# A change to a kernel

A Trainium2 kernel in raw Bass. Each change is traced through the code before it is run; then its result is given, and at the end why.

## The inputs

From the reference program:

~~~python
D_MODEL = 1024
BATCH = 1
SEQ = 1024
DEPTH = 1
DEC_BATCH = 8
DEC_SEQ = 8
PAST_LEN = 2048
PAGE_SIZE = 128
HEAD_DIM = 64
N_HEADS = 8
N_KV_HEADS = 2
ATTN_WIDTH = N_HEADS * HEAD_DIM
KV_WIDTH = N_KV_HEADS * HEAD_DIM
ROPE_DIM = HEAD_DIM // 4
ROPE_THETA = 500000.0
IDX_HEADS = 8
IDX_DIM = 64
TOPK_MAX = 256
QBLK = 128
POOL_WIDTH = D_MODEL - ATTN_WIDTH
POOL_WINDOWS = (2, 4, 8, 16)
POOL_GROUP = POOL_WIDTH // len(POOL_WINDOWS)
POOL_STATE = max(POOL_WINDOWS) - 1
MIX_WIDTH = POOL_WIDTH + ATTN_WIDTH
IN_SPLITS = (POOL_WIDTH, ATTN_WIDTH, KV_WIDTH, KV_WIDTH, IDX_HEADS * IDX_DIM, IDX_DIM, IDX_HEADS)
IN_WIDTH = POOL_WIDTH + ATTN_WIDTH + 2 * KV_WIDTH + IDX_HEADS * IDX_DIM + IDX_DIM + IDX_HEADS
N_GROUPS = 4
EXPERTS_PER_GROUP = 8
N_EXPERTS = N_GROUPS * EXPERTS_PER_GROUP
EXPERT_TOPK = 2
EXPERT_HIDDEN = 256
MOE_BLOCK = 128
NORM_EPS = 1e-6
kernel_name = 'hybrid_pool_dsa_hmoe_step'
_drawn_inputs = setup_inputs
def setup_inputs(seed: int = 0) -> dict:
    key = jax.random.key(seed)
    ks = jax.random.split(key, 24)
    n_pages = PAST_LEN // PAGE_SIZE
    n_pool = (DEC_BATCH * n_pages * 5) // 4
    f32 = jnp.float32
    nrm = lambda k, shape, s: jax.random.normal(k, shape, f32) * s
    page_table = jax.random.permutation(ks[6], n_pool)[:DEC_BATCH * n_pages].reshape(DEC_BATCH, n_pages).astype(jnp.int32)
    return {
        'x_prompt': nrm(ks[0], (BATCH, SEQ, D_MODEL), 1.0),
        'x_sample': nrm(ks[1], (DEC_BATCH, DEC_SEQ, D_MODEL), 1.0),
        'cache_k': nrm(ks[2], (DEPTH, n_pool, PAGE_SIZE, N_KV_HEADS, HEAD_DIM), 1.0),
        'cache_v': nrm(ks[3], (DEPTH, n_pool, PAGE_SIZE, N_KV_HEADS, HEAD_DIM), 1.0),
        'cache_idx_k': nrm(ks[4], (DEPTH, n_pool, PAGE_SIZE, IDX_DIM), 1.0),
        'state_pool': nrm(ks[5], (DEPTH, DEC_BATCH, POOL_STATE, POOL_WIDTH), 1.0),
        'page_table': page_table,
        'norm_mix_g': 1.0 + nrm(ks[7], (DEPTH, D_MODEL), 0.05),
        'w_in': nrm(ks[8], (DEPTH, D_MODEL, IN_WIDTH), D_MODEL ** -0.5),
        'pool_w': nrm(ks[9], (DEPTH, len(POOL_WINDOWS), POOL_GROUP, POOL_GROUP), POOL_GROUP ** -0.5),
        'pool_scale': 1.0 + nrm(ks[10], (DEPTH, POOL_WIDTH), 0.1),
        'w_out': nrm(ks[11], (DEPTH, MIX_WIDTH, D_MODEL), MIX_WIDTH ** -0.5),
        'norm_ffn_g': 1.0 + nrm(ks[12], (DEPTH, D_MODEL), 0.05),
        'router_group_w': nrm(ks[13], (DEPTH, D_MODEL, N_GROUPS), D_MODEL ** -0.5),
        'router_group_b': nrm(ks[14], (DEPTH, N_GROUPS), 0.01),
        'router_expert_w': nrm(ks[15], (DEPTH, D_MODEL, N_EXPERTS), D_MODEL ** -0.5),
        'router_expert_b': nrm(ks[16], (DEPTH, N_EXPERTS), 0.01),
        'expert_w_gate': nrm(ks[17], (DEPTH, N_EXPERTS, D_MODEL, EXPERT_HIDDEN), D_MODEL ** -0.5),
        'expert_w_up': nrm(ks[18], (DEPTH, N_EXPERTS, D_MODEL, EXPERT_HIDDEN), D_MODEL ** -0.5),
        'expert_w_down': nrm(ks[19], (DEPTH, N_EXPERTS, EXPERT_HIDDEN, D_MODEL), EXPERT_HIDDEN ** -0.5),
        'final_norm_g': 1.0 + nrm(ks[20], (D_MODEL,), 0.05),
    }
def setup_inputs(seed=0):
    import zlib
    import numpy as np
    out = dict(_drawn_inputs(seed))
    spreads = {}
    factors = {'router_group_b': 3.865, 'router_expert_b': 3.827}
    for name, (base, spread) in spreads.items():
        noise = np.random.default_rng([zlib.crc32(name.encode()), seed]).standard_normal(out[name].shape)
        drawn = base * np.exp(spread * noise) if base else spread * noise
        out[name] = __import__('jax').numpy.asarray(drawn.astype(out[name].dtype))
    for name, factor in factors.items():
        out[name] = (out[name] * factor).astype(out[name].dtype)
    return out
~~~

## The kernel

This version passes the check below. Parts that the changes do not touch are left out, as marked.

~~~python
from contextlib import ExitStack
import numpy as np
import concourse.bass as bass
from concourse import mybir
F32 = mybir.dt.float32
BF16 = mybir.dt.bfloat16
U32 = mybir.dt.uint32
I32 = mybir.dt.int32
ALU = mybir.AluOpType
ACT = mybir.ActivationFunctionType
AX = mybir.AxisListType
P = 128
D = 1024
KC = D // P
SEQ = 1024
NT = SEQ // P
SB, ST = 8, 8
SR = SB * ST
NTOK = SEQ + SR
TILES = NT + 1
PAST, PAGE = 2048, 128
NPG = PAST // PAGE
SLOTS = PAST // P
LS = PAST + ST
HLS = PAST // 2 + ST
# ... lines 26 to 28 left out
TOPK = 256
NIN = 1864
CU, CQ, CK, CV, CQI, CKI, CWI = 0, 512, 1024, 1152, 1280, 1792, 1856
WINDOWS = (2, 4, 8, 16)
HALO = 15
NG, EPG = 4, 8
NE = NG * EPG
HID = 256
CAP = 96
OVB = 2 * NTOK // CAP
# ... lines 39 to 44 left out
COARSE = 18
FINE = ITERS + 2 - COARSE
# ... lines 47 to 49 left out
PER_GROUP = NE // 4
ROUNDS = 24
# ... lines 52 to 56 left out
UT = BLK + HALO
NKI = 2 * NKV * HD + HD + NH
ORDER = [NT] + list(range(NT))
ASKING = [7, 6, 5, 4, 3, 2, NT]
NEAR, FAR = (2, 3, 4), (5, 6, 7)
CC = {}
_at = 0
for _n, _w in (("ident", P), ("eps", 1), ("z", 1), ("dmask", P), ("tri", P), ("ones", P), ("cos", TILES * ROPE), ("sin", TILES * ROPE),
               ("pinv", 4 * 16), ("iota", NE), ("slot", CAP), ("tailmask", ST), ("diag", ST), ("tokid", TILES), ("pad", 1), ("padd", 1), ("steps", COARSE), ("enough", 3), ("pmod", 1)):
    CC[_n] = (_at, _at + _w)
    _at += _w
NCONST = _at
FIRST = CC["dmask"][0]
def constants():
    c = np.zeros((P, NCONST), np.float32)
    def put(name, a):
        lo, hi = CC[name]
        a = np.asarray(a, np.float32)
        c[:a.shape[0], lo:hi] = a.reshape(a.shape[0], -1)
    r = np.arange(P)
    put("ident", np.eye(P))
    put("dmask", np.where(r[None, :] <= r[:, None], 0.0, -BIG))
    put("tri", (r[:, None] < r[None, :]))
    put("ones", np.ones((P, P)))
# ... lines 81 to 84 left out
    pos[NT, :SR] = PAST + np.arange(SR) % ST
    ang = (pos[:, :, None] * inv).astype(np.float32)
    co, si = np.cos(ang), np.sin(ang)
    put("cos", np.concatenate([co, co], -1).transpose(1, 0, 2))
    put("sin", np.concatenate([-si, si], -1).transpose(1, 0, 2))
    put("pinv", np.tile(np.stack([1.0 / np.minimum(np.arange(16) + 1, w) for w in WINDOWS]).reshape(1, -1), (P, 1)))
    put("iota", np.tile(np.arange(NE)[None], (P, 1)))
    put("slot", np.tile(np.arange(CAP)[None], (P, 1)))
    rs = np.arange(SR)
    put("tailmask", np.where(np.arange(ST)[None] <= (rs % ST)[:, None], 0.0, -BIG))
    put("diag", ((r % ST)[:, None] == np.arange(ST)[None]))
    tok = np.arange(TILES)[None] * P + r[:, None]
    put("tokid", np.minimum(tok, NTOK - 1) + 1)
    put("pad", NTOK + 1 + r[:, None])
    put("padd", NTOK + 1 + CAP + (r[:, None] % 32))
    put("pmod", (r % (P // NPG))[:, None])
    put("eps", np.full((P, 1), EPS))
    put("steps", np.tile(-(2.0 ** -(np.arange(COARSE) + 1))[None], (P, 1)))
    put("enough", np.tile(P * (np.array([2, 3, 4]) + 1) - 2 * TOPK + 0.5, (P, 1)))
    s = np.zeros((SR, SB, NH, ST), np.float32)
    for b in range(SB):
        for t in range(ST):
# ... lines 107 to 116 stand in the diff
            pool_w, pool_scale, w_out, norm_ffn_g, router_group_w, router_group_b, router_expert_w,
            router_expert_b, expert_w_gate, expert_w_up, expert_w_down, final_norm_g, const_table, head_select,
            y_prompt, y_sample, k_prompt, v_prompt, idx_k_prompt, pool_prompt,
            k_sample, v_sample, idx_k_sample, pool_sample):
    ctx = ExitStack()
    with ctx:
# ... lines 123 to 125 left out
        mem = ctx.enter_context(nc.sbuf_tensor("mem", [P, TOTAL], F32))
        ps = ctx.enter_context(nc.psum_tensor("ps", [P, 8, 512], F32))
        at = [0]
        def cut(n, shape=None, dt=F32):
# ... lines 130 to 142 left out
        gb = cut(D)
        psc = cut(4)
        early = at[0]
        kT = cut(NTOK)
        q_at = at[0]
        qT = cut(4 * NTOK, (4, NTOK))
        kiT = cut(NTOK)
        V = cut(TILES * P, (TILES, P))
        mix_at = at[0]
        mixP = cut(4 * NTOK, (4, NTOK))
# ... lines 153 to 163 left out
        QD = cut(SB * P, (SB, 2, NH, ST))
        Ztwice = mem[:, mix_at:mix_at + 1024].rearrange("p (h a d) -> p h a d", h=NH, a=2)
        QB = cut(SB * SR, (SB, 2, GH, ST))
        persistent = at[0]
        w2 = cut(KC * CK, (KC, CK))
        xnT = cut(KC * NTOK, (KC, NTOK))
# ... lines 170 to 178 left out
        rounds = cut(3 * COARSE, (3, COARSE))
# ... lines 180 to 188 left out
        uS = cut(4 * SB * (ST + HALO), (4, SB, ST + HALO))
# ... lines 190 to 196 left out
        WD = cut(SB * (P + ST))
        assert at[0] <= sign_at
        at[0] = mix_at
        xb = cut(3 * D, (3, D))
# ... lines 201 to 204 left out
        wout = cut(8 * D, (8, D))
# ... lines 206 to 222 left out
        hb = cut(2 * D, (2, D))
        x2 = cut(2 * D, (2, D))
        x2T = cut(D, (KC, P))
# ... lines 226 to 254 left out
        slot_sum, slot_pad = mixP[0:CAP, 3, 320:320 + NE], mixP[0:CAP, 3, 352:352 + NE]
# ... lines 256 to 263 left out
        zrow = mem[:, sc_at + 3 * SLOTS * P:sc_at + 3 * SLOTS * P + P]
        Vnew = mem[0:ST, spare_at:spare_at + SB * P].rearrange("t (b n) -> t b n", b=SB)
        assert at[0] <= TOTAL
        at[0] = early
        rows_at = TOTAL - 12 * D
        wgu, wdn = [], []
        at[0] = persistent + 1400
        xg = cut(2 * D, (2, D))
# ... lines 272 to 276 left out
        sixth_at = fifth_at + 2 * KC * HID + 2 * D
        for start, end in ((q_at, mix_at), (mask_at_word, rl_end), (rows_at, rows_at + 6 * D), (rows_at + 6 * D, TOTAL),
# ... lines 279 to 281 left out
            wdn.append(cut(2 * D, (2, D)))
            assert at[0] <= end
        at[0] = mask_at_word + 6 * D
# ... lines 285 to 287 left out
        wdn.append(cut(2 * D, (2, D)))
        assert at[0] <= rows_at
        at[0] = fifth_at
        hc = cut(TILES * D, (TILES, D))
        sq = xg[:, 0, 0:D // 2].bitcast(BF16)
        at[0] = mix_at
        ob = cut(2 * D, (2, D))
# ... lines 295 to 297 left out
        def const(name, rows=P):
            lo, hi = CC[name]
            return con[0:rows, lo:hi]
# ... lines 301 to 353 left out
        lists = rcut(3 * 3 * ROUNDS // 3)
        shared_list = rcut(3 * ROUNDS // 3)
# ... lines 356 to 363 left out
            return ps[0:r, b, 0:n]
        def rowsof(ap, i):
            return ap[0][i * P:(i + 1) * P] if i < NT else ap[1]
        x_rows = (x_prompt[0], x_sample.rearrange("b t d -> (b t) d"))
        k_rows = (k_prompt[0, 0].rearrange("t g d -> t (g d)"), k_sample[0].rearrange("b t g d -> (b t) (g d)"))
        v_rows = (v_prompt[0, 0].rearrange("t g d -> t (g d)"), v_sample[0].rearrange("b t g d -> (b t) (g d)"))
        ik_rows = (idx_k_prompt[0, 0], idx_k_sample[0].rearrange("b t d -> (b t) d"))
        y_rows = (y_prompt[0], y_sample.rearrange("b t d -> (b t) d"))
        h_dram = nc.dram_tensor("h_rows", (NTOK + P, D), F32, kind="Internal").ap()
        xn_dram = nc.dram_tensor("xn_rows", (NTOK, D), F32, kind="Internal").ap()
        w_dram = nc.dram_tensor("index_weights", (SR, NH), F32, kind="Internal").ap()
        slot_dram = nc.dram_tensor("slot_tokens", (NBLK * CAP + 2 * NTOK, 8), I32, kind="Internal").ap()
        w_in_k = w_in[0].rearrange("(p c) n -> p c n", c=KC)
        gate_k = expert_w_gate[0].rearrange("e (p c) n -> e p c n", c=KC)
        up_k = expert_w_up[0].rearrange("e (p c) n -> e p c n", c=KC)
        down_k = expert_w_down[0].rearrange("e (c p) n -> e p c n", c=2)
        SPP = PAGE // SLOTS
# ... lines 381 to 386 left out
        order = [("T0", ("x", 0)), ("T1", ("x", 0))]
# ... lines 388 to 569 left out
        toki_ready, zrow_ready, pads_cleared, slots_cleared, dest_ready = sem("toki_ready"), sem("zeros_ready"), sem("padding_rows_cleared"), sem("slots_cleared"), sem("dest_ready")
# ... lines 571 to 576 left out
        xg_in, eo_out = ([sem(f"{n}{s}") for s in range(2)] for n in ("xg_in", "eo_out"))
        xT_filled, xT_emptied = [sem(f"xT_filled{c}") for c in range(2)], [sem(f"xT_emptied{c}") for c in range(2)]
# ... lines 579 to 598 left out
        def dyn(ap, e):
            return ap[e] if isinstance(e, int) else ap[bass.ds(e, 1)].rearrange("a p c n -> (a p) c n")
# ... lines 601 to 604 left out
        def of_round(t, kind, rows_=slice(0, P)):
            n = 24 * (t % 3) + 8 * kind + t // 3
            col = lists[rows_, n:n + 1]
            return col if kind == 2 else col.bitcast(U32)
# ... lines 609 to 614 left out
        def _(sp):
# ... lines 616 to 631 left out
            sp.dma_start(pool_sample[0, :, 0:HALO - ST, :], state_pool[0, :, ST:HALO, :]).then_inc(state_out, 16)
# ... lines 633 to 642 left out
            for a in range(2):
                for h in range(NH):
                    sp.dma_start(wsc[a * SR + h * ST:a * SR + (h + 1) * ST, :], w_dram.rearrange("(b t) h -> h t b", t=ST)[h],
# ... lines 646 to 662 left out
            def tail(i):
                s, r = i % 2, rows(i)
                summed(sp, i)
                if i == NT:
                    sp.dma_start(rowsof_dram(h_dram, i).rearrange("t (q n) -> t q n", q=4), hbS).then_inc(h_out[s], 16)
                else:
                    sp.dma_start(rowsof_dram(h_dram, i), hb[0:r, s, :]).then_inc(h_out[s], 16)
                sp.wait_ge(x2_ready, i + 1)
                sp.dma_start(rowsof_dram(xn_dram, i), x2[0:r, s, :]).then_inc(x2_out[s], 16)
# ... lines 672 to 676 left out
                if i == NT:
                    sp.dma_start(hbS, rowsof(x_rows, i).rearrange("t (q n) -> t q n", q=4)).then_inc(xr_in[s], 16)
                else:
                    sp.dma_start(hb[0:r, s, :], rowsof(x_rows, i)).then_inc(xr_in[s], 16)
            residual(0)
            residual(1)
            sp.wait_ge(zrow_ready, 1)
            sp.dma_start(h_dram[NTOK:NTOK + P].rearrange("p (c n) -> p c n", n=P),
                         zrow.unsqueeze(1).broadcast_to([P, D // P, P])).then_inc(pads_cleared, 16)
            for i in range(NT):
                tail(i)
                if i + 2 < NT or i == NT - 2:
                    residual(i + 2)
            def weights(e, w):
                for half, src in ((0, gate_k), (1, up_k)):
                    sp.dma_start(wgu[w][:, half], dyn(src, e)).then_inc(we_in[w], 16)
# ... lines 693 to 705 left out
            for r in range(3):
                sp.dma_start(lists[CAP:P, 24 * r:24 * (r + 1)], shared_list[32 * r:32 * (r + 1), :]).then_inc(lists_in, 16)
            sp.wait_ge(phase2, 4)
            tiles_out(sp, h_out, TILES)
            sp.wait_ge(xg_in[0], rows_landed(0))
# ... lines 711 to 722 left out
            with sp.If(some > 0):
                with sp.Fori(0, OVB) as j:
                    sp.wait_ge(ov_pe, j * 3 + 3)
                    e = sp.value_load(ovb[0:1, bass.ds(j, 1)], min_val=0, max_val=NE - 1)
# ... lines 727 to 733 left out
            for s in range(2):
                sp.wait_ge(eo_out[s], 16 * (ROUNDS // 2))
            for i in range(TILES):
                if i >= OQ:
                    sp.wait_ge(hc_in[i % OQ], 16 * (i // OQ))
                sp.dma_start(hc[0:rows(i), i, :], rowsof_dram(h_dram, i)).then_inc(hc_in[i % OQ], 16)
# ... lines 740 to 745 left out
        def _(pool):
            steps = [0]
            def link(ins):
                steps[0] += 1
                ins.then_inc(pool_step, 1)
                pool.wait_ge(pool_step, steps[0])
# ... lines 752 to 756 left out
            pool.tensor_copy(mask[:, 0:P], const("dmask")).then_inc(init_done, 1)
            pool.tensor_copy(mask[:, 2 * P:3 * P], const("dmask")).then_inc(init_done, 1)
            link(pool.tensor_copy(selb[0:SR].rearrange("p b r -> p (b r)"), SC[0:SR, 0:SB * SR]))
            def turn_halves(z, heads, i, r):
                c = cs("cos", i, r).unsqueeze(1).broadcast_to([r, heads, ROPE])
                s = cs("sin", i, r).unsqueeze(1).broadcast_to([r, heads, ROPE])
# ... lines 763 to 796 left out
            def pooling(n):
                unit = UNITS[n]
                copied(pool, "1", *(("T0", ("u", n)) if unit == "S" else ("B5", ("U", n))))
                if unit == "S":
                    T, depth = ST + HALO, 4
# ... lines 802 to 824 left out
                else:
                    g, b = unit
                    src, w = (sa, sb_, sa, sb_)[g], WINDOWS[g]
                    if b == 0:
                        lo = CC["pinv"][0] + 16 * g
# ... lines 830 to 834 left out
            def index_keys(b):
                if b >= 4:
                    take(pool, "2a", "TR1", b - 4)
                pool.indirect_dma_start(kin[b % 4].rearrange("p s d -> p (s d)"), None, ci_rows,
                                        bass.IndirectOffsetOnAxis(ap=pidx[:, b:b + 1], axis=0)).then_inc(ki_in[b % 4], 16)
            for n in range(TILES):
                rope_keys(n)
                if n == 0:
                    pool.wait_ge(pt_in, 16 * SPP)
                    pool.tensor_scalar(pidx, pt_i, float(SPP), const("pmod")[:, 0:1], ALU.mult, ALU.add).then_inc(pidx_ready, 1)
            for n in range(len(ASKING)):
                rope_index_queries(n)
            for n in range(TILES):
                pooling(n)
                rope_q(n)
                if n == 2:
                    copied(pool, "1", "T0", ("q", 0))
                    for g in range(NKV):
                        q0 = qT[HD * g:HD * (g + 1), :, SEQ:NTOK].rearrange("p h (b t) -> p b h t", b=SB)
                        link(pool.tensor_copy(QB[HD * g:HD * (g + 1), :, g, :, :], q0))
                if n == 1:
# ... lines 856 to 860 left out
                    for a in range(2):
                        half = slice(a * SR, (a + 1) * SR)
                        spread = WD[half, :].rearrange("p (b n) -> p b n", b=SB)[:, :, a * SR:a * SR + ST]
                        pool.tensor_tensor(spread, con[half, CC["diag"][0]:CC["diag"][1]].unsqueeze(1).broadcast_to([SR, SB, ST]),
                                           wsc[half, :].unsqueeze(2).broadcast_to([SR, SB, ST]), ALU.mult).then_inc(weights_spread, 1)
# ... lines 866 to 880 left out
            pool.iota(toki.rearrange("p i k c -> p i (k c)"), pattern=[[P, TILES], [0, 16]], base=1, channel_multiplier=1).then_inc(toki_ready, 1)
# ... lines 882 to 885 left out
            def past(buf, src, b, arrived):
                s = b % len(buf)
                pool.indirect_dma_start(buf[s].rearrange("p s d -> p (s d)"), None, src,
                                        bass.IndirectOffsetOnAxis(ap=pidx[:, b:b + 1], axis=0)).then_inc(arrived[s], 16)
            pool.wait_ge(phase2a, 3)
            pool.memset(zrow, 0.0).then_inc(zrow_ready, 1)
# ... lines 892 to 923 left out
                    if p >= 2:
                        take(pool, "2c", "PV", p - 2)
                    past(Vin, cv_rows, b, V_in)
            pool.drain().then_inc(phase2, 1)
# ... lines 928 to 937 stand in the diff
            def add_rows(e, out_rows, done):
                pool.indirect_dma_start(h_dram, bass.IndirectOffsetOnAxis(ap=slot_dst[0:CAP, e:e + 1], axis=0),
                                        out_rows, None, compute_op=ALU.add).then_inc(done, 16)
            for rows_, e in ((slice(0, CAP), own(0)), (slice(CAP, P), shared(0))):
                n = rows_.stop - rows_.start
                pool.indirect_dma_start(xg[rows_, 0, :], None, xn_dram,
                                        bass.IndirectOffsetOnAxis(ap=slot_tok[0:n, e:e + 1], axis=0)).then_inc(xg_in[0], 16)
            pool.wait_ge(lists_in, 48)
            rows_of(1)
            tiles_out(pool, h_out, TILES)
            pool.wait_ge(pads_cleared, 16)
            pool.wait_ge(targets_ready, 1)
            rows_of(2)
            rows_of(3)
            for t in range(ROUNDS):
                if t + 4 < ROUNDS:
# ... lines 954 to 961 stand in the diff
            pool.wait_ge(dest_ready, 1)
            some = pool.value_load(ovb[0:1, OVB:OVB + 1], min_val=0, max_val=OVB)
            with pool.If(some > 0):
                for i in range(TILES):
                    r = rows(i)
                    for k in range(2):
                        pool.indirect_dma_start(slot_dram, bass.IndirectOffsetOnAxis(ap=dest[0:r, i, k:k + 1], axis=0),
# ... lines 969 to 976 left out
                link(pool.tensor_scalar(over_pad[0:CAP, :], over_id[0:CAP, :], 0.0, const("pad", CAP)[:, 0:1], ALU.is_equal, ALU.mult))
# ... lines 978 to 980 left out
                for j in range(OVB):
# ... lines 982 to 984 left out
                    pool.indirect_dma_start(xg[0:CAP, 0, :], None, xn_dram,
                                            bass.IndirectOffsetOnAxis(ap=slot_tok[0:CAP, NE + j:NE + j + 1], axis=0)).then_inc(ov_x, 16)
# ... lines 987 to 994 left out
        def _(pe):
            mm = nc.tensor.matmul
            tr = nc.tensor.transpose
            def keep_warm(bank_, times):
                for _ in range(times):
                    mm(ps[:, bank_, :], const("ident"), con[:, 0:512], start=True, stop=True)
# ... lines 1001 to 1005 left out
            def x_turn(n):
                r = rows(ORDER[n])
                pe.wait_ge(xn_ready, n + 1)
                for c in range(2):
                    claim(pe, "1", f"T{c}", ("x", n))
                    for j in range(4):
                        ins = tr(ps[:, c, j * P:j * P + r], xb[0:r, n % 3, 4 * c + j:D:KC], ident(r))
                    ins.then_inc(filled[f"1T{c}"], 1)
            def keys_values(n, between):
                r = rows(ORDER[n])
                tok = slice(ORDER[n] * P, ORDER[n] * P + r)
# ... lines 1017 to 1059 left out
            def index_queries(n, between):
                i = ASKING[n]
                r = rows(i)
                tok = slice(i * P, i * P + r)
# ... lines 1064 to 1075 left out
            def pool_inputs(n, between):
# ... lines 1077 to 1080 left out
                for k in range(KC):
                    if unit == "S":
                        ins = both_halves(5, xnT[:, k, SEQ:NTOK], w2[:, k, 0:CQ], k, KC)
                        continue
                    g, tok = unit[0], slice(BLK * unit[1], BLK * (unit[1] + 1))
# ... lines 1086 to 1089 left out
            def queries(n, between):
                r = rows(ORDER[n])
                tok = slice(ORDER[n] * P, ORDER[n] * P + r)
# ... lines 1093 to 1180 left out
            def s_scores(b):
                lhs = QD[:, b].rearrange("p a h t -> p (a h t)")
                for q in range(3):
# ... lines 1184 to 1189 left out
                    else:
                        mm(ps[:, 7, 0:ST], lhs, kiT[:, SEQ + b * ST:SEQ + (b + 1) * ST],
                           start=True, stop=True).then_inc(filled["2aPS2"], 1)
            def weighted(b):
# ... lines 1194 to 1196 left out
                for q in range(3):
                    copied(pe, "2a", f"PS{q}", b)
                    w = 512 if q < 2 else ST
# ... lines 1200 to 1223 left out
            def q_k(i, h):
# ... lines 1225 to 1227 left out
                for lo in range(0, w, 512):
                    e = min(512, w - lo)
                    for g in range(NKV):
                        half = slice(HD * g, HD * (g + 1))
# ... lines 1232 to 1243 left out
            def p_v(i, h):
# ... lines 1245 to 1249 left out
                for j in range(i + 1):
                    for g in range(NKV):
                        half = slice(HD * g, HD * (g + 1))
# ... lines 1253 to 1255 left out
            def tail(t):
                kind, i = t[0], t[1]
                r = rows(i)
                tok = slice(i * P, i * P + r)
# ... lines 1260 to 1269 left out
                elif kind == "OP":
# ... lines 1271 to 1275 left out
                    if i == NT:
                        for k in range(4):
                            if t[2] == 4:
                                ins = both_halves(bank_, mixS[:, k, :], wout[:, 4 + k, :], k, 4)
                            else:
                                cols = wout[:, k, :].rearrange("p (a q n) -> p q a n", a=2, q=2)[:, t[2]]
# ... lines 1282 to 1418 left out
            mm(ps[:, 7, 0:NE], const("ones"), ASUM[:, :], start=True, stop=True).then_inc(filled["2bM"], 1)
# ... lines 1420 to 1438 left out
            def rows_turn(t):
                pe.wait_ge(xg_in[t % 2], rows_landed(t))
                for c in range(2):
# ... lines 1442 to 1445 left out
                    ins.then_inc(xT_filled[c], 1)
# ... lines 1447 to 1506 left out
        def _(act):
# ... lines 1508 to 1512 left out
            def root(n):
                r = rows(ORDER[n])
                act.wait_ge(ssq_ready, n + 1)
                fn(std[0:r, n:n + 1], ssq[0:r, n:n + 1], ACT.Sqrt, scale=1.0 / D, bias=const("eps", r)).then_inc(std_ready, 1)
# ... lines 1517 to 1615 left out
            def keep_u_turned(n):
                take(act, "1", "T0", ("u", n))
                if UNITS[n] == "S":
# ... lines 1619 to 1621 left out
                    for b in range(SB):
                        act.dma_start(pool_sample[0, b, HALO - ST:HALO, :], stt_in[b * ST:(b + 1) * ST, :]).then_inc(u_out, 16)
# ... lines 1624 to 1626 left out
            def coarse():
                act.wait_ge(coarse_ready, 1)
                act.wait_ge(kv_out, 48 * TILES)
                for step in range(COARSE):
# ... lines 1631 to 1636 left out
                    for a in range(3):
                        act.wait_ge(coarse_step, 9 * step + 1 + a)
                        fn(above_k[:, a:a + 1], signs[:, a:a + 1], ACT.Sign, bias=const("enough")[:, a:a + 1]).then_inc(coarse_step, 1)
# ... lines 1640 to 1734 left out
            def tail(t):
# ... lines 1736 to 1743 left out
                elif kind == "SQ":
# ... lines 1745 to 1754 left out
                    fn(std2[0:r, i:i + 1], ssq2[0:r, i:i + 1], ACT.Sqrt, scale=1.0 / D, bias=const("eps", r)).then_inc(std2_ready, 1)
# ... lines 1756 to 1805 left out
            def keep_probs(p):
                for c in range(5):
# ... lines 1808 to 1813 left out
                    else:
                        copy(PTs[0:ST, SLOTS, :], ps[0:ST, 5 + part, 0:P]).then_inc(emptied[f"2cTK{part}"], 1)
# ... lines 1816 to 1821 left out
            def keep_turned(p):
                part = tk_use["o", p, 0]
                take(act, "2c", f"TK{part}", ("o", p, 0))
                for g in range(NKV):
                    half = slice(HD * g, HD * (g + 1))
                    pv = ps[half, 5 + part, 0:P].rearrange("p (a k h t) -> p a k h t", a=2, k=NKV, h=GH)[:, :, g]
                    ins = copy(mixS[half, :, 2 * p * ST:2 * (p + 1) * ST].rearrange("p h (a t) -> p a h t", a=2), pv)
# ... lines 1829 to 1855 left out
            def keep_xgT(t):
                act.wait_ge(xT_filled[0], t + 1)
                copy(xgT[:, t % 2, 0:4, :], four(ps[:, 0, :], P)).then_inc(xT_emptied[0], 1)
            def keep_out(t):
# ... lines 1860 to 1863 left out
                if t >= 2:
                    act.wait_ge(eo_out[s], 16 * (t // 2))
                copy(ob[:, s, 0:512], ps[:, 5, :], scale=of_round(t, 2)).then_inc(dn_emptied[0], 1)
# ... lines 1867 to 1885 left out
            fn(stat[:, 254:255], const("z"), ACT.Sqrt)
            for i in range(TILES):
# ... lines 1888 to 1893 left out
                fn(std3[0:r, i:i + 1], ssq3[0:r, i:i + 1], ACT.Sqrt, scale=1.0 / D, bias=const("eps", r)).then_inc(std3_ready, 1)
        @block.vector
        def _(dve):
            v = nc.vector
            steps = [0]
            def link(ins):
                steps[0] += 1
                ins.then_inc(dve_step, 1)
                dve.wait_ge(dve_step, steps[0])
            def sum_squares(n):
# ... lines 1904 to 1906 left out
                v.tensor_tensor_reduce(out=(junk, selG, selT)[n % 3][0:r, 0:D], in0=x, in1=x, scale=1.0, scalar=0.0, op0=ALU.mult, op1=ALU.add,
# ... lines 1908 to 1930 left out
            def bound(group, c0):
                R, cols = group[0][2], slice(c0, c0 + len(group))
                lo, hi, mid = (x[0:R, cols] for x in (lo_, hi_, mid_))
# ... lines 1934 to 1943 left out
            def halve(group, c0, step, base):
                n = len(group)
                R, cols = group[0][2], slice(c0, c0 + n)
                lo, hi, mid, midh, cnt = (x[0:R, cols] for x in (lo_, hi_, mid_, midh_, cnt_))
                bounds, moved = bounds_[0:R, :, cols], moved_[0:R, :, cols]
                keep = const("iota", R)[:, 0:2].unsqueeze(2).broadcast_to([R, 2, n])
# ... lines 1950 to 1960 left out
                v.scalar_tensor_tensor(out=moved, in0=cnt.unsqueeze(1).broadcast_to([R, 2, n]), scalar=float(TOPK), in1=keep,
# ... lines 1962 to 1964 left out
                v.copy_predicated(bounds, moved.bitcast(U32), midh.unsqueeze(1).broadcast_to([R, 2, n])).then_inc(step, 1)
# ... lines 1966 to 1968 left out
            def unhalve(group, c0):
                R, cols = group[0][2], slice(c0, c0 + len(group))
                v.tensor_scalar(lo_[0:R, cols], lo_[0:R, cols], 2.0, None, ALU.mult)
                link(v.tensor_scalar(hi_[0:R, cols], hi_[0:R, cols], 2.0, None, ALU.mult))
# ... lines 1973 to 1994 left out
            def prompt_group(tiles):
                return [(scv(i), P * (i + 1), P, const("dmask"), lambda t, i=i: [(maskv(i), t)], (junk, selG, selT)) for i in tiles]
            def halvings(group, c0, times):
                base, per = steps[0], len(group) + 3
                for it in range(times):
                    run(halve(group, c0, dve_step, base + it * per))
                steps[0] += per * times
                dve.wait_ge(dve_step, steps[0])
            def ask_coarse(c0):
                cols = slice(c0, c0 + 3)
                lo, hi, mid = lo_[:, cols], hi_[:, cols], mid_[:, cols]
                v.tensor_scalar(negmid, mid, -1.0, None, ALU.mult)
                link(v.tensor_tensor(signs, hi, lo, ALU.subtract))
                for a in range(3):
                    v.tensor_scalar(rounds[:, a, :], const("steps"), signs[:, a:a + 1], None, ALU.mult)
                link(v.scalar_tensor_tensor(out=reach, in0=lo, scalar=-1.0, in1=hi, op0=ALU.mult, op1=ALU.max))
                link(v.tensor_scalar(reach, reach, 2.0 ** -19, None, ALU.mult))
                v.scalar_tensor_tensor(out=reach, in0=signs, scalar=2.0 ** -COARSE, in1=reach, op0=ALU.mult, op1=ALU.add)\
                    .then_inc(coarse_ready, 1)
            def take_coarse(c0):
                cols = slice(c0, c0 + 3)
                lo, hi, mid = lo_[:, cols], hi_[:, cols], mid_[:, cols]
                dve.wait_ge(coarse_ready, 1)
                dve.wait_ge(coarse_step, 9 * COARSE)
# ... lines 2019 to 2079 left out
            def route(i):
# ... lines 2081 to 2091 left out
                link(v.tensor_scalar(oh4[0:r, :], const("iota", r)[:, 0:NG], r1[0:r, 4:5], None, ALU.is_equal))
                link(v.tensor_scalar(oh4[0:r, :], oh4[0:r, :], -1.0, BIG, ALU.add, ALU.mult))
                pen = oh4[0:r, :].unsqueeze(2).broadcast_to([r, NG, EPG])
# ... lines 2095 to 2101 left out
                for k in range(2):
                    link(v.tensor_scalar(OH[0:r, k, :], const("iota", r), EF[0:r, i, k:k + 1], None, ALU.is_equal))
# ... lines 2104 to 2111 left out
            def rank(i):
# ... lines 2113 to 2120 left out
                for n in range(2):
                    ins = v.tensor_scalar(slot_hot_s[n], const("slot", r), RK[0:r, i, n:n + 1], None, ALU.is_equal)
                ins.then_inc(hot_ready, 1)
                v.tensor_tensor(ASUM[0:r, :], ASUM[0:r, :], A[0:r, :], ALU.add).then_inc(ASUM_ready, 1)
            def slots(i):
                take(dve, "2b", "M", ("SL", i))
                v.tensor_tensor(slot_sum, ps[0:CAP, 7, 0:NE], slotP[:, 0:NE], ALU.add).then_inc(emptied["2bM"], 1)
                copied(dve, "2b", "M", ("SL", i))
                v.tensor_scalar(slot_tok[0:CAP, 0:NE], slot_sum, 1.0, 0.0, ALU.subtract, ALU.max).then_inc(slots_ready, 1)
            def targets():
                by_group = lambda x: x.rearrange("p (g m) -> p g m", g=4)
                for cols, pad in ((slice(0, 6), "pad"), (slice(6, 8), "padd")):
                    link(v.tensor_scalar(by_group(slot_pad)[:, :, cols], by_group(slot_sum)[:, :, cols], 0.0, const(pad, CAP)[:, 0:1],
                                         ALU.is_equal, ALU.mult))
                v.scalar_tensor_tensor(out=slot_dst[0:CAP, 0:NE], in0=slot_sum, scalar=-1.0, in1=slot_pad, op0=ALU.add, op1=ALU.add)\
                    .then_inc(targets_ready, 1)
                dve.wait_ge(targets_ready, 1)
                dve.wait_ge(slots_ready, 1)
# ... lines 2139 to 2150 stand in the diff
                link(v.tensor_reduce(best[:, :], scores, AX.X, ALU.max))
                link(v.tensor_tensor(T8[:, :, :], scores, best[:, :].unsqueeze(2).broadcast_to(eight), ALU.is_equal))
                link(v.scalar_tensor_tensor(out=T8[:, :, :], in0=T8[:, :, :], scalar=-float(2 * NE),
                                            in1=const("iota").unsqueeze(1).broadcast_to(eight), op0=ALU.mult, op1=ALU.add))
                link(v.tensor_reduce(at_[:, :], T8[:, :, :], AX.X, ALU.min))
                link(v.tensor_tensor(hot, T8[:, :, :], at_[:, :].unsqueeze(2).broadcast_to(eight), ALU.is_equal))
            def route_prompt():
                four = [P, NT, NG]
                groups = gx[:, 0:NT * NG].rearrange("p (i g) -> p i g", g=NG)
                apart = gx[:, NT * NG:NT * (NG + 1)]
                link(v.tensor_reduce(gbest[:, :], L8[:, :, 0:NG], AX.X, ALU.max))
                link(v.tensor_tensor(groups, L8[:, :, 0:NG], gbest[:, :].unsqueeze(2).broadcast_to(four), ALU.subtract))
                link(v.tensor_scalar(g4[:, :, :], groups, 0.0, -float(2 * NE), ALU.is_equal, ALU.mult))
                link(v.tensor_tensor(g4[:, :, :], g4[:, :, :], const("iota")[:, 0:NG].unsqueeze(1).broadcast_to(four), ALU.add))
                link(v.tensor_reduce(gat[:, :], g4[:, :, :], AX.X, ALU.min))
                link(v.tensor_tensor(gpen[:, :, :], g4[:, :, :], gat[:, :].unsqueeze(2).broadcast_to(four), ALU.not_equal))
                link(v.tensor_scalar(gpen[:, :, :], gpen[:, :, :], -BIG, None, ALU.mult))
                for g in range(NG):
                    ins = v.tensor_tensor(E8[:, :, g * EPG:(g + 1) * EPG], L8[:, :, NG + g * EPG:NG + (g + 1) * EPG],
                                          gpen[:, :, g:g + 1].broadcast_to([P, NT, EPG]), ALU.add)
# ... lines 2171 to 2183 left out
            def rank_prompt():
# ... lines 2185 to 2191 left out
                for n in range(2):
                    v.tensor_tensor(token_hot[n][:, :, 0:NE], OH8[:, n], const("tokid")[:, 0:NT].unsqueeze(2).broadcast_to([P, NT, NE]), ALU.mult)
                    v.tensor_tensor(slot_hot[n], RK[:, 0:NT, n].unsqueeze(2).broadcast_to([P, NT, CAP]),
                                    const("slot").unsqueeze(1).broadcast_to([P, NT, CAP]), ALU.is_equal)
# ... lines 2196 to 2199 left out
            def weigh_prompt():
# ... lines 2201 to 2206 left out
                for n in range(2):
                    ins = v.tensor_tensor(token_hot[n][:, :, NE:2 * NE], OH8[:, n], CW[:, 0:NT, n].unsqueeze(2).broadcast_to([P, NT, NE]), ALU.mult)
                ins.then_inc(hot_ready, 1)
            def tail(t):
# ... lines 2211 to 2251 left out
                elif kind == "RK":
                    for n in range(2):
                        link(v.tensor_scalar(token_hot_s[n], OH[0:r, n, :], const("tokid", r)[:, i:i + 1], None, ALU.mult))
# ... lines 2255 to 2271 left out
            def selections():
# ... lines 2273 to 2281 left out
                yield from select([(SCs[0:SR, :], LS, SR, const("tailmask", SR), None, (sJ, sG, sT))], 6, sample_step, admitted)
# ... lines 2283 to 2287 left out
            for t in tasks_elsewhere:
# ... lines 2289 to 2303 left out
                elif kind == "V":
                    if t[2] == PAIRS - 1:
# ... lines 2306 to 2308 left out
                        e8 = slice(8 * (i % 2), 8 * (i % 2) + 8)
                        link(v.reciprocal(einv[:, e8], esum[:, e8]))
                        inv = einv[:, e8].rearrange("p (g b) -> p b g", g=NKV).unsqueeze(3).broadcast_to([P, GH, NKV, HD])
# ... lines 2312 to 2367 left out
            def keep_xgT(t):
                dve.wait_ge(xT_filled[1], t + 1)
                v.tensor_copy(xgT[:, t % 2, 4:8, :], ps[:, 1, :].rearrange("p (j t) -> p j t", j=4)).then_inc(xT_emptied[1], 1)
            def keep_out(t):
# ... lines 2372 to 2375 left out
                if t >= 2:
                    dve.wait_ge(eo_out[s], 16 * (t // 2))
                v.tensor_scalar(ob[:, s, 512:1024], ps[:, 6, :], of_round(t, 2), None, ALU.mult).then_inc(dn_emptied[1], 1)
# ... lines 2379 to 2385 left out
            def destinations():
                link(v.tensor_scalar(ovT[:, :], const("iota"), float(CAP), float(CAP), ALU.mult, ALU.add))
                many = NTOK // CAP
                wide = places[:, 0:NE * many].rearrange("p (e j) -> p e j", e=NE)
                link(v.tensor_tensor(wide, cntE[:, :].unsqueeze(2).broadcast_to([P, NE, many]),
                                     ovT[:, 0:many].unsqueeze(1).broadcast_to([P, NE, many]), ALU.is_gt))
# ... lines 2392 to 2398 left out
                link(v.tensor_tensor(wide, const("iota").unsqueeze(1).broadcast_to([P, n, NE]),
                                     efl.unsqueeze(2).broadcast_to([P, n, NE]), ALU.is_equal))
                link(v.tensor_tensor(wide, wide, ovS[:, :].unsqueeze(1).broadcast_to([P, n, NE]), ALU.mult))
# ... lines 2402 to 2410 left out
                link(v.tensor_tensor(wide, ovX[:, :].unsqueeze(1).broadcast_to([P, OVB, NE]),
                                     const("iota")[:, 0:OVB].unsqueeze(2).broadcast_to([P, OVB, NE]), ALU.is_le))
# ... lines 2413 to 2427 left out
            for s in range(2):
                dve.wait_ge(eo_out[s], 16 * (ROUNDS // 2))
# ... lines 2430 to 2455 left out
_OUTS = [(1, SEQ, D), (SB, ST, D), (1, 1, SEQ, NKV, HD), (1, 1, SEQ, NKV, HD), (1, 1, SEQ, HD), (1, 1, HALO, 512),
         (1, SB, ST, NKV, HD), (1, SB, ST, NKV, HD), (1, SB, ST, HD), (1, SB, HALO, 512)]
def kernel(**inputs):
# ... lines 2459 to 2462 left out
    table, spread = constants()
    values = [(name, np.ascontiguousarray(inputs[name])) for name in _INS] + [("const_table", table), ("head_select", spread)]
    for name, a in values:
        arrays[f"in_{name}"] = a
        args.append(nc.dram_tensor(f"in_{name}", a.shape, mybir.dt.from_np(a.dtype), kind="ExternalInput").ap())
    for i, shape in enumerate(_OUTS):
        args.append(nc.dram_tensor(f"out_{i}", shape, F32, kind="ExternalOutput").ap())
# ... lines 2470 to 2472 left out
~~~

## The check

Each version is built for the chip and then run in the instruction-level simulator with its race detector on. The run must end, and the outputs must be finite and agree with the reference within bounds. A version can fail by a data race, a semaphore race, a deadlock, NaN or inf, wrong values, a read of memory that it has not written, or a refusal by the build. The simulator fills memory that was never written with NaN and refuses most reads of bytes that still belong to an earlier tile. The race detector takes semaphore waits and drains, with what follows from them, as order. Queue order serves between TensorE's matmuls and transposes, except in the row-tile case below; on another engine it does not order a compute instruction's write after an earlier compute instruction's read, whatever the distance. It also counts as data races, when nothing orders them, two engines on one PSUM bank and 32-partition quadrant, reads included; two matmuls from different row tiles of one tiling mode into one bank and quadrant; and two Pool instructions in which different Q7 cores both read or both write the same 16 partitions, the cores being counted from each operand's start partition. A wait on an engine's compute instruction covers its earlier compute instructions. Most reads of SBUF or PSUM bytes last written under another tensor's name are refused, padding included.

## Change 1, to the kernel above

~~~diff
--- before.py
+++ after.py
@@ -107,10 +107,11 @@
             s[b * ST + t, b, :, t] = 1.0
     return c, s.reshape(SR, SB * SR)
 def own(t):
-    return PER_GROUP * (t // 6) + t % 6
+    g, r = t // 3, t % 3
+    return PER_GROUP * ((g + 1 + r) % 4) + 3 * (g // 4) + r
 def shared(t):
     g = t // 3
-    return PER_GROUP * ((g // 2 + 2) % 4) + 6 + g % 2
+    return PER_GROUP * (g % 4) + 6 + g // 4
 def mask_at(i):
     return P * (i * (i + 1) // 2)
 def program(nc, x_prompt, x_sample, cache_k, cache_v, cache_idx_k, state_pool, page_table, norm_mix_g, w_in,
@@ -928,10 +929,13 @@
             pool.wait_ge(slots_ready, 1)
             tiles_out(pool, x2_out, TILES)
             def rows_of(t):
-                if t >= 2:
-                    pool.wait_ge(xT_filled[1], t - 1)
-                pool.indirect_dma_start(xg[:, t % 2, :], None, xn_dram,
-                                        bass.IndirectOffsetOnAxis(ap=of_round(t, 0), axis=0)).then_inc(xg_in[t % 2], 16)
+                if t < 2:
+                    pool.indirect_dma_start(xg[:, t % 2, :], None, xn_dram,
+                                            bass.IndirectOffsetOnAxis(ap=of_round(t, 0), axis=0)).then_inc(xg_in[t % 2], 16)
+                    return
+                pool.wait_ge(xT_filled[1], t - 1)
+                pool.indirect_dma_start(xg[:, t % 2, :], None, xn_dram, bass.IndirectOffsetOnAxis(ap=of_round(t, 1), axis=0),
+                                        bounds_check=NTOK - 1, oob_is_err=False).then_inc(xg_in[t % 2], 16)
             def add_round(t):
                 pool.indirect_dma_start(h_dram, bass.IndirectOffsetOnAxis(ap=of_round(t, 1), axis=0),
                                         ob[:, t % 2, :], None, compute_op=ALU.add).then_inc(eo_out[t % 2], 16)
@@ -954,8 +958,8 @@
                     rows_of(t + 4)
                 for c in range(2):
                     pool.wait_ge(dn_emptied[c], t + 1)
-                if t:
-                    pool.wait_ge(eo_out[(t - 1) % 2], 16 * ((t - 1) // 2 + 1))
+                if t >= 2:
+                    pool.wait_ge(eo_out[t % 2], 16 * (t // 2))
                 add_round(t)
             for s in range(2):
                 pool.wait_ge(eo_out[s], 16 * (ROUNDS // 2))
@@ -2139,12 +2143,13 @@
                 for kind, table in enumerate((slot_tok, slot_dst, slot_w)):
                     table = by_group(table[0:CAP, 0:NE])
                     typed = lambda x: x if kind == 2 else x.bitcast(U32)
+                    table = table.rearrange("p g m -> p m g")
                     for r in range(3):
-                        v.tensor_copy(typed(lists[0:CAP, 24 * r + 8 * kind:24 * r + 8 * kind + 8]).rearrange("p (g v) -> p g v", v=2),
-                                      table[:, :, r:6:3])
-                    to = typed(shared_list[0:CAP, 8 * kind:8 * kind + 8]).rearrange("p (g v) -> p g v", v=2)
-                    v.tensor_copy(to[:, 0:2, :], table[:, 2:4, 6:8])
-                    ins = v.tensor_copy(to[:, 2:4, :], table[:, 0:2, 6:8])
+                        to = typed(lists[0:CAP, 24 * r + 8 * kind:24 * r + 8 * kind + 8]).rearrange("p (h z) -> p h z", h=2)
+                        v.tensor_copy(to[:, :, 0:3 - r], table[:, r:6:3, 1 + r:4])
+                        v.tensor_copy(to[:, :, 3 - r:4], table[:, r:6:3, 0:1 + r])
+                    to = typed(shared_list[0:CAP, 8 * kind:8 * kind + 8]).rearrange("p (h z) -> p h z", h=2)
+                    ins = v.tensor_copy(to, table[:, 6:8, :])
                 ins.then_inc(lists_ready, 1)
             def first_in(scores, best, at_, hot):
                 eight = [P, NT, NE]
~~~

### Trace

1. Hunks in order.
 - `own(t)` and `shared(t)`: the order in which 32 experts meet the 24 rounds.
 - `rows_of`: rounds t >= 2 gather into `xg[:, t % 2]` with `of_round(t, 1)`, adding `bounds_check=NTOK - 1, oob_is_err=False`.
 - Round loop: before `add_round(t)`, the wait on round t-1's `eo_out` becomes a wait on round t-2's, so adds into `h_dram` may overlap.
 - List building on VectorE: new slices of `slot_tok`, `slot_dst`, `slot_w` into `lists` and `shared_list`.

2. Is the new order a permutation? With g = t//3 and r = t%3, t=0 gives own 8 and shared 6. t=1 gives own 8*2+1 = 17. t=2 gives 8*3+2 = 26. t=12 (g=4) gives 8*1+3 = 11. t=23 (g=7, r=2) gives group (7+1+2)%4 = 2, member 5, so 21. Each member 0..5 meets four different groups, making 24 own experts. Shared gives groups 0..3 with member 6, then with member 7. All 32 occur once.

3. Do the lists match? `of_round` reads column 24*(t%3) + 8*kind + t//3. The destination view `(h z)` places t//3 = 4h + z. For r=0, z=0..2 receives groups 1..3 and z=3 receives group 0. For r=1, z=0,1 receives 2,3 and z=2,3 receives 0,1. For r=2, z=0 receives 3 and z=1..3 receives 0..2. Each equals (z+1+r)%4. The member slice `r:6:3` gives r and r+3 for h=0,1, as `own` does. Shared copies `table[:, 6:8, :]`, member 6+h and group z, as `shared` does. Shapes are [96,2,3-r], [96,2,1+r] and [96,2,4] on both sides. Only free-dimension views change. The final `ins` is the last copy of its kind, and `ins.then_inc(lists_ready, 1)` still follows the outer loop's last copy.

4. Does the gather use the right indices? `slot_dst` is slot_sum - 1 + slot_pad. A filled slot has token+1 in slot_sum and pad 0, giving the token, equal to `slot_tok`. An empty own slot gives NTOK+p, and an empty shared one NTOK+96+(p%32). These exceed NTOK-1 = 1087 and are skipped. Both list kinds reach partitions 96..127 through the `lists[CAP:P, ...]` DMAs, for which Pool executes `pool.wait_ge(lists_in, 48)`. Rounds 2 and 3 follow it.

5. What stands in skipped rows of `xg`? Round 0 fills slot 0 in two parts, partitions 0..95 and 96..127, using `slot_tok`, where empty slots became 0 by `ALU.max`. Round 1 uses kind 0 and fills all 128 partitions of slot 1. Round 2 therefore leaves finite rows of round 0, and round 23 leaves finite rows of earlier odd rounds. `of_round(t, 2)` scales them, and an empty slot's weight comes from a one-hot sum with no contributor, zero. The exact lines of `slot_w` are left out. No NaN follows from the printed lines.

6. Is the overwrite of `xg` ordered? `pool.wait_ge(xT_filled[1], t - 1)` for t=2 waits for value 1, after PE's transposes of round 0. For t=23 it waits for 22, round 21's completion. The early `return` only skips this for t < 2, which had no wait before.

7. Which adds may now overlap? At t=0 and t=1 no `eo_out` wait is made. At t=2 the wait is `eo_out[0] >= 16`, at t=3 `eo_out[1] >= 16`, at t=12 `eo_out[0] >= 96`, at t=23 `eo_out[1] >= 176`. Each semaphore has one add in flight, so its counts are not mixed. Add 1, however, may issue while add 0 is unfinished, and likewise every pair (t-1, t).

8. Can real tokens coincide in such a pair? `gpen` masks every group but one, so both experts of a token share a group. Rounds 0 and 1: own groups 1 and 2, shared group 0 in both, different 32-slot pieces of expert 6. Rounds 2 and 3: own 3 with shared 0, against own 2 with shared 1. Rounds 11 and 12: own (3+3)%4 = 2 with shared 3, against own 1 with shared 0. Generally at a boundary own g+3, shared g meet own g+2, shared g+1, all different. Pieces of one shared expert name different tokens. Real rows are disjoint.

9. Can padding rows coincide? `const("pad")` is NTOK+1+r, dependent on partition only. Thus an empty slot 95 of expert 8 in round 0 names `h_dram` row NTOK+95 = 1183, and an empty slot 95 of expert 17 in round 1 names row 1183 too. The two experts need an empty slot at one position. There are 2*1088 = 2176 assignments over 32 experts, 68 each on average against CAP=96, so ends of lists are commonly empty. The same happens for shared pieces: `padd` is 32 rows reused by all, so piece 2 of one expert and piece 0 of the next may both name one of rows 1184..1215 when the latter is short. Over 23 adjacent pairs a common own padding slot is practically certain.

10. Does any line order these accesses? The add passes no bounds check: `pool.indirect_dma_start(h_dram, ..., ob[:, t % 2, :], None, compute_op=ALU.add)` performs padding accumulations. `dn_emptied[c] >= t + 1` says that `ob` was filled for round t. The producer's `eo_out[s]` wait for round t concerns round t-2 again. No wait covers t-1. The Trainium skill's page "DMA: Bandwidth & Descriptors" says DMAs on one queue are not ordered and that an accumulate beside another access of the same bytes must await the earlier completion semaphore. Zero addends make the values harmless, but the accesses remain unordered read-modify-writes.

11. Remaining end conditions. After the loop Pool waits for `eo_out[s]` at 16*12 on both semaphores, so overflow handling comes after all adds; SP makes the same two waits before the final `hc` loads. The overflow path itself is untouched. Hidden weight-loading lines cannot be checked, though `own` and `shared` are the shared source of expert numbers.

12. Weighing. The reorder, lists and bounded gather are consistent on the printed lines. The riskiest change is the weakened `eo_out` wait: real rows are separated by group, padding rows are not. If the detector looks at touched rows, or at the whole of `h_dram`, adjacent rounds should be reported as a data race, first at rounds 0 and 1 or soon after. The doubt is whether it records indirect accumulates against each other; otherwise the outputs should be right.

Verdict before the run: it fails with a data race (chance of passing: 32 in 100).

### Result

The version failed with a data race.

~~~text
RaceCondition: Single-core race (core 0)
READ(h_rows) without proper synchronization with prior op WRITE(h_rows) that updates eo_out0 to 16, but this READ only waited on eo_out0 >= 0. Both are SDMA packets (numbered per (queue, engine) ring, over the whole run, in the order their producers registered them): prior is packet #58 on SWDGE queue 0 (qPoolDynamic) engine 10; current is packet #60 on SWDGE queue 0 (qPoolDynamic) engine 10: same ring (engine 10), but no packet from #58 up to (not including) #60 carries DMB, and a bit on the later packet itself orders nothing before it. Remedy: DMB on the earlier packet (or one between them)  [cut]
Prior Instruction I-1025 :  PL DMACopy out=[dt.float32@h_rows_set:[[1024, 1216], [1, 1024]]] in=[dt.float32@mem_set+10263:[[53200, 128], [1, 1024]], dt.uint32@mem_set+26360:[[53200, 128], [1, 1]], R[Pool_last_index_1023]] queue=qPoolDynamic mode=Copy oob_is_err=True cce_op=AluOpType.add single_packet=False ant_dge_precooked=False  update:S[eo_out0]+=16
Current Instruction I-1034 :  PL DMACopy out=[dt.float32@h_rows_set:[[1024, 1216], [1, 1024]]] in=[dt.float32@mem_set+11287:[[53200, 128], [1, 1024]], dt.uint32@mem_set+26384:[[53200, 128], [1, 1]], R[Pool_last_index_1032]] queue=qPoolDynamic mode=Copy oob_is_err=True cce_op=AluOpType.add single_packet=False ant_dge_precooked=False  update:S[eo_out1]+=16
~~~

## Trying a fix

Step 9 found it: the message's prior add updates `eo_out0` to 16, so it is round 0, and the current one, updating `eo_out1`, is round 1; they share padding rows. The repair must keep padding out of `add_round`, leaving the overlap allowed. The message is cut.

~~~diff
--- before.py
+++ after.py
@@ -939,5 +939,6 @@
             def add_round(t):
                 pool.indirect_dma_start(h_dram, bass.IndirectOffsetOnAxis(ap=of_round(t, 1), axis=0),
-                                        ob[:, t % 2, :], None, compute_op=ALU.add).then_inc(eo_out[t % 2], 16)
+                                        ob[:, t % 2, :], None, bounds_check=NTOK - 1, oob_is_err=False,
+                                        compute_op=ALU.add).then_inc(eo_out[t % 2], 16)
             def add_rows(e, out_rows, done):
                 pool.indirect_dma_start(h_dram, bass.IndirectOffsetOnAxis(ap=slot_dst[0:CAP, e:e + 1], axis=0),
~~~

Indices of `NTOK` and above are skipped, so adjacent adds touch only real tokens, and step 8 separates those by group or by piece. The completion count of 16 should stand, as it must for the bounded gather. The risks are that a bounded accumulate is treated differently from a bounded gather, or that the detector takes all of `h_rows` as touched. The row-wise reading seems likelier, since the message names packets. Chance of passing: 75 in 100.

The patched version passed the check.

The pass confirms that skipping the padding rows in `add_round` ends the race with adjacent rounds still free to overlap. The patch cures the fault and gives up only the additions into those rows; it was not run on a chip. "must keep padding out of `add_round`" is too strong: restoring the wait on round t-1, at the cost of the overlap, or giving adjacent rounds different padding rows would also serve.

## Why change 1 failed

The deciding rule, on the Trainium skill's page "DMA: Bandwidth & Descriptors", is that an accumulate touching bytes of an earlier one needs that one's completion semaphore. In the starting kernel the t-1 wait protected these rows. On a chip an update may be lost, but by the printed code only in padding rows with zero addends (the `slot_w` build is partly left out). Outputs are likely unharmed; not run.

The trace in hindsight. The forecast was right, by the right cause. Steps 9 and 10 decided it: shared padding rows, and no wait covering round t-1. Step 5's zero weight for empty slots rested partly on left-out lines. Step 12's doubt is settled: the detector does hold indirect accumulates against each other. It also goes by rows touched, not by the whole of `h_dram`, since the patched version keeps the same waits and only skips the padding rows.

To carry over. When a change lets an indirect accumulate overlap another DMA on the same tensor because their real rows are disjoint, check the rows named by empty slots too. Padding rows shared between the two DMAs still need order, for instance a wait on the earlier DMA's semaphore, unless they are made disjoint or skipped.
